# A change to a kernel

A Trainium2 kernel in Tile for eight cores. Each change is traced through the code before it is run; then its result is given, and at the end why.

## The inputs

From the reference program:

~~~python
D_MODEL = 1024
BATCH = 1
SEQ = 256
DEPTH = 2
CHUNK = 64
HEAD_DIM = 64
EPS = 1e-6
ATTN_HEADS = 8
ATTN_WIDTH = ATTN_HEADS * HEAD_DIM
LEFT_CHUNKS = 8
BAND_CHUNKS = LEFT_CHUNKS + 1
BAND_LEN = BAND_CHUNKS * CHUNK
MAX_REL = 128
REL_TABLE = MAX_REL + CHUNK
SSM_WIDTH = D_MODEL // 4
SSM_GROUP = 16
SSM_GROUPS = SSM_WIDTH // SSM_GROUP
SSM_STATE = 64
DT_MIN = 1e-3
DT_MAX = 1e-1
RET_HEADS = 4
RET_WIDTH = RET_HEADS * HEAD_DIM
ROPE_BASE = 10000.0
MIX_WIDTH = ATTN_WIDTH + SSM_WIDTH + RET_WIDTH
IN_WIDTH = 3 * ATTN_WIDTH + SSM_WIDTH + 4 * RET_WIDTH
N_GROUPS = 4
EXPERTS_PER_GROUP = 8
N_EXPERTS = N_GROUPS * EXPERTS_PER_GROUP
TOP_K = 2
EXPERT_FF = 256
kernel_name = "hybrid_streaming_encoder_hmoe"
~~~

The reference program's inputs, by name, type and shape, before any split over the cores:

~~~text
x: bfloat16 [1, 256, 1024]
c: bfloat16 [1, 1024]
norm1_g: bfloat16 [2, 1024]
norm2_g: bfloat16 [2, 1024]
w_ada: bfloat16 [2, 1024, 6144]
b_ada: bfloat16 [2, 6144]
w_in: bfloat16 [2, 1024, 2816]
attn_rel_bias: bfloat16 [2, 8, 192]
ssm_a_re: bfloat16 [2, 16, 64]
ssm_a_im: bfloat16 [2, 16, 64]
ssm_log_dt: bfloat16 [2, 16]
ssm_b_re: bfloat16 [2, 16, 64, 16]
ssm_b_im: bfloat16 [2, 16, 64, 16]
ssm_c_re: bfloat16 [2, 16, 16, 64]
ssm_c_im: bfloat16 [2, 16, 16, 64]
ssm_d: bfloat16 [2, 256]
ssm_w_glu: bfloat16 [2, 256, 256]
ssm_b_glu: bfloat16 [2, 256]
ret_gn_g: bfloat16 [2, 256]
w_out: bfloat16 [2, 1024, 1024]
moe_w_group: bfloat16 [2, 1024, 4]
moe_b_group: bfloat16 [2, 4]
moe_w_expert: bfloat16 [2, 1024, 32]
moe_b_expert: bfloat16 [2, 32]
moe_w_gate: bfloat16 [2, 32, 1024, 256]
moe_w_up: bfloat16 [2, 32, 1024, 256]
moe_w_down: bfloat16 [2, 32, 256, 1024]
final_g: bfloat16 [1024]
~~~

## The kernel

This version passes the check below. Parts that the changes do not touch are left out, as marked.

~~~python
import math
import numpy as np
import ml_dtypes
import concourse.bass as bass
from concourse import mybir
BF = mybir.dt.bfloat16
F32 = mybir.dt.float32
I32 = mybir.dt.int32
E = mybir.EngineType
A = mybir.ActivationFunctionType
O = mybir.AluOpType
X = mybir.AxisListType.X
# ... lines 13 to 15 left out
MAGIC = 12582912.0
C1 = 6.28125
C2 = 2.0 * math.pi - C1
# ... lines 19 to 38 left out
def _tables():
    bf = ml_dtypes.bfloat16
    ident = np.eye(128, dtype=np.float32)
    anti = ident[::-1].copy()
    ones = np.full((128, 128), 1.0 / 1024.0, np.float32)
# ... lines 44 to 67 left out
    lg = np.log1p(-np.exp2(-5.0 - np.arange(4)))
    dec = np.zeros((4, 128, 384), np.float32)
    for h in range(4):
        for j in range(128):
            for n in range(384):
                i, jj = (n, j) if n < 256 else (n - 128, j + 128)
                if i >= jj:
                    dec[h, j, n] = math.exp(lg[h] * (i - jj)) / 8.0
    return cst, sel.reshape(4, 512).astype(bf), dec.astype(bf)
def kernel(tc, ins, outs):
# ... lines 78 to 85 left out
    V, S, G, PE, SP = nc.vector, nc.scalar, nc.gpsimd, nc.tensor, nc.sync
    sync = mybir.DependencyInfo(mybir.DependencyClass.Sync, mybir.DependencyReason.DATA)
    def tt(o, a, b, op, e=None):
        return (e or V).tensor_tensor(out=o, in0=a, in1=b, op=op)
    def ts(o, a, s1, op0, s2=None, op1=None, e=None):
        kw = {} if op1 is None else dict(op1=op1)
        return (e or V).tensor_scalar(out=o, in0=a, scalar1=s1, scalar2=s2, op0=op0, **kw)
    def stt(o, a, s, b, op0, op1):
        return V.scalar_tensor_tensor(out=o, in0=a, scalar=s, in1=b, op0=op0, op1=op1)
# ... lines 95 to 99 left out
    ):
        def ps(dt=F32, name="ps"):
            return pm.tile([128, 512 if dt == F32 else 1024], dt, name=name, tag="ps")
# ... lines 103 to 106 left out
        h2k = [[kp.tile([128, 2, 512], BF, name=f"h2k{l}{j}") for j in range(2)] for l in range(2)]
        msk = [kp.tile([128, 2, 4], BF, name=f"msk{l}") for l in range(2)]
        cwk = [kp.tile([128, 2, 4], BF, name=f"cwk{l}") for l in range(2)]
        mrv = [[kp.tile([128, 8, 64], BF, name=f"mrv{l}{j}") for j in range(4)] for l in range(2)]
        hT1 = [[kp.tile([128, 4, 256], BF, name=f"hT1_{l}{j}") for j in range(2)] for l in range(2)]
        fin = [kp.tile([128, 2, 256], BF, name=f"fin{j}") for j in range(4)]
        shared = [t[:] for t in modp + yta + yts + ytr + sum(h2k, []) + msk + cwk + sum(mrv, []) + hT1[0] + hT1[1] + fin]
        with tc.collective(replica_groups=RG, shared_outs=shared, sems=len(shared)) as cc:
            nsem = [0]
            def xchg(dst, src, **kw):
                sem = cc.sems[nsem[0]]
                nsem[0] += 1
                inc = cc.remote_dma_broadcast_einops(dst, src, remote_sem=sem, **kw)
                cc.wait_inc(sem, inc, acquire=[dst])
            paced = []
            WINDOW = 4
            def pload(o, i):
                d = SP.dma_start(out=o, in_=i)
                if len(paced) >= WINDOW:
                    tc.add_manual_dep(d.ins, paced[-WINDOW].ins.name, sync, reason="pace")
                paced.append(d)
                return d
            ccol = kp.tile([128, 1], BF, name="ccol")
            SP.dma_start(out=ccol[:], in_=ins["c"][:, :].rearrange("o p -> p o"))
            wada = kp.tile([128, 6144], BF, name="wada", tag="wada")
            SP.dma_start(out=wada[:, 0:2048], in_=ins["w_ada"][0, :, 0:2048])
            xown = kp.tile([32, 1024], BF, name="xown")
            cst = kp.tile([128, 2304], BF, name="cst")
            SP.dma_start(out=cst[:, 0:256], in_=cst_d[:, 0:256])
            SP.dma_start(out=xown[:], in_=ins["x"][0, bass.ds(pid * 32, 32), :])
            rb = kp.tile([2, 192], BF, name="rb")
            bgl = kp.tile([1, 2, 256], BF, name="bgl")
            are = kp.tile([128, 2], BF, name="are")
            aim = kp.tile([128, 2], BF, name="aim")
            ldt = kp.tile([128, 2], BF, name="ldt")
            for g in range(2):
                G.dma_start(out=ldt[g * 64:(g + 1) * 64, :],
                            in_=bass.AP(ins["ssm_log_dt"][:, :].tensor, g, [[0, 64], [2, 2]]))
            G.dma_start(out=are[:], in_=ins["ssm_a_re"][:, :, :].rearrange("l g p -> (g p) l"))
            G.dma_start(out=aim[:], in_=ins["ssm_a_im"][:, :, :].rearrange("l g p -> (g p) l"))
# ... lines 147 to 152 stand in the diff
            onesrow = kp.tile([1, 32], BF, name="onesrow")
            V.memset(onesrow[:], 1.0)
            bbs = [kp.tile([128, 2, 32], BF, name=f"bb{l}") for l in range(2)]
            for l in range(2):
                V.memset(bbs[l][:], 0.0)
            cb = kp.tile([32, 2, 2, 128], BF, name="cb")
            V.memset(cb[:], 0.0)
            ident, ones = cst[:, 0:128], cst[:, 128:256]
# ... lines 161 to 180 left out
            plain = lambda o, i: SP.dma_start(out=o, in_=i)
            load_win(0, plain, range(2))
            rowsA = kp.tile([96, 128], BF, name="rowsA")
            SP.dma_start(out=rowsA[:], in_=ins["b_ada"][:, :].rearrange("l (j p) -> (l j) p", p=128))
            rowsB = kp.tile([40, 128], BF, name="rowsB")
            SP.dma_start(out=rowsB[0:16, :], in_=ins["norm1_g"][:, :].rearrange("l (j p) -> (l j) p", p=128))
            SP.dma_start(out=rowsB[16:32, :], in_=ins["norm2_g"][:, :].rearrange("l (j p) -> (l j) p", p=128))
            SP.dma_start(out=rowsB[32:40, :], in_=ins["final_g"][:].rearrange("(j p) -> j p", p=128))
            SP.dma_start(out=rb[:], in_=ins["attn_rel_bias"][:, :, :].rearrange("l h n -> (l h) n"))
# ... lines 190 to 193 left out
            dec = kp.tile([128, 384], BF, name="dec")
            gng = kp.tile([128, 2, 32], BF, name="gng")
            gnh = kp.tile([128, 2, 32], F32, name="gnh")
            mod = kp.tile([128, 96], F32, name="mod")
            bada = kp.tile([128, 96], F32, name="bada")
            gvec = kp.tile([128, 40], F32, name="gvec")
            scal = kp.tile([128, 4, 8], F32, name="scal")
# ... lines 201 to 206 stand in the diff
                    PE.matmul(p[:, j:j + 1], lhsT=w[:, (c0 % 48 + j) * 128:(c0 % 48 + j + 1) * 128],
                              rhs=cond[:], start=True, stop=True)
                m = kp.tile([128, n], F32, name=f"mods{i}")
                def go():
                    last = V.tensor_copy(m[:], p[:, 0:n])
                    xchg(modp[i][:], m[:], repeat="R p f -> S p R f")
                    return last
# ... lines 214 to 229 stand in the diff
                    S.activation(out=sq[:, 4 * j:4 * j + 4], in_=xT[:, 4 * j:4 * j + 4], func=A.Square)
                    for k in range(4 * j, 4 * j + 4):
                        PE.matmul(p[:, 0:32], lhsT=ones, rhs=sq[:, k, :], start=(k == 0), stop=(k == 7))
                if pre is not None:
                    pre()
                if nwarm:
                    warm(nwarm)
                m = wk.tile([128, 32], F32, name="nms")
                S.activation(out=m[:], in_=p[:, 0:32], func=A.Sqrt, bias=epst[:])
                xs = wk.tile([128, 8, 32], F32, name="nxs")
                r = wk.tile([128, 32], F32, name="nrs")
                rb_ = r[:].unsqueeze(1).to_broadcast([128, 4, 32])
                if r_first:
                    V.reciprocal(out=r[:], in_=m[:])
                    for j in range(2):
                        q = slice(4 * j, 4 * j + 4)
                        mark["x"] = tt(xs[:, q], xT[:, q], rb_, O.mult)
                    V.tensor_copy(rbx[:, 0:127], rb[:, 0:1].to_broadcast([2, 127]))
                    V.tensor_copy(rbx[:, 127:319], rb[:])
                    V.tensor_copy(rbx[:, 319:512], rb[:, 191:192].to_broadcast([2, 193]))
                    SP.dma_start(out=scr[:, :], in_=rbx[:])
                s, sh = scale_shift()
                sb = [s[:, 4 * j:4 * j + 4].unsqueeze(2).to_broadcast([128, 4, 32]) for j in range(2)]
                if not r_first:
                    for j in range(2):
                        q = slice(4 * j, 4 * j + 4)
                        tt(xs[:, q], xT[:, q], sb[j], O.mult)
                    mark["r"] = V.reciprocal(out=r[:], in_=m[:])
                if reload is not None:
                    S.activation(out=dmy[0:1, 1:2], in_=m[0:1, 0:1], func=reload, scale=0.0)
                qs = [slice(4 * j, 4 * j + 4) for j in range(2)]
                xr = [wk.tile([128, 4, 32], F32, name=f"nxr{j}") for j in range(2)]
# ... lines 262 to 277 stand in the diff
                    if l == 0:
                        mod_recv(0, 0, 16)
                    else:
                        mod_recv(2, 48, 16)
                    return make_scale(l, 0)
                h1b = [kp.tile([128, 4, 32], BF, name=f"h1b{l}{j}") for j in range(2)]
                last = norm(xT, ss, [t[:] for t in h1b], nwarm=(20 if l == 0 else 16), r_first=(l == 0), reload=reload, pre=pre)
                for j in range(2):
                    xchg(hT1[l][j][:], h1b[j][:], repeat="R p k t -> S p k (R t)")
                return last
            cosT, ssA, ssB = [], [], []
            def ssm_tables(l, extra=()):
                c2 = kp.tile([128, 512], BF, name=f"cosT{l}")
                s2 = kp.tile([128, 512], BF, name=f"sinA{l}")
                s3 = kp.tile([128, 512], BF, name=f"sinB{l}")
                jobs = [(o, s_, None) for o, s_ in extra] + [(c2[:, 0:256], 0.25, l), (s2[:, 0:256], 0.0, l)]
                fs, ks = [], []
                for i, (o, s_, l_) in enumerate(jobs):
                    n = 2 if l_ is None else 256
                    f = wk.tile([128, n], F32, name=f"scf{n}{i % 2}", tag=f"scf{n}{i % 2}")
                    if l_ is None:
                        ts(f[:], fr[:], s_, O.add)
                    else:
                        ts(f[:], trow, fr[:, l:l + 1], O.mult, s_, O.add)
                    fs.append(f)
                for i, (o, s_, l_) in enumerate(jobs):
                    n = 2 if l_ is None else 256
                    k_ = wk.tile([128, n], F32, name=f"sck{n}{i % 2}", tag=f"sck{n}{i % 2}")
                    ts(k_[:], fs[i][:], MAGIC, O.add, MAGIC, O.subtract)
                    ks.append(k_)
                for f, k_ in zip(fs, ks):
                    tt(f[:], f[:], k_[:], O.subtract)
                for f, (o, s_, l_) in zip(fs, jobs):
                    S.activation(out=o, in_=f[:], func=A.Sin, scale=TWO_PI)
                cosT.append(c2)
                ssA.append(s2)
                ssB.append(s3)
                def fin():
                    G.tensor_copy(c2[:, 256:512], c2[:, 0:256])
                    ts(s2[:, 256:512], s2[:, 0:256], -1.0, O.mult, e=G)
                    G.tensor_copy(s3[:, 0:256], s2[:, 0:256])
                    G.tensor_copy(s3[:, 256:512], s2[:, 0:256])
                return fin
            def ssm_weights(l):
# ... lines 322 to 324 left out
                ts(t1[:], br[:, l], wr[:, l:l + 1], O.mult)
                ts(t2[:], br[:, l], wi[:, l:l + 1], O.mult)
                for g in range(2):
                    q = slice(g * 64, (g + 1) * 64)
                    tt(bb[q, 0, g * 16:(g + 1) * 16], t1[q, 0, :], t2[q, 1, :], O.subtract)
                    tt(bb[q, 1, g * 16:(g + 1) * 16], t1[q, 1, :], t2[q, 0, :], O.add)
            def ssm_weights_t(l):
# ... lines 332 to 334 left out
                for j in range(2):
                    PE.transpose(p[0:32, j * 128:(j + 1) * 128], bb[:, j, :], ident)
# ... lines 337 to 339 left out
                for j in range(2):
                    PE.transpose(p[:, j * 32:(j + 1) * 32], cb[:, l, j, :], ident[0:32, 0:32])
                V.tensor_copy(cT[:, 0, :], p[:, 0:32])
                ts(cT[:, 1, :], p[:, 0:32], -1.0, O.mult)
                ts(cT[:, 2, :], p[:, 32:64], -1.0, O.mult)
                dg = kp.tile([32, 32], BF, name=f"dg{l}")
                ts(dg[:], ident[0:32, 0:32], dd[:, l:l + 1], O.mult)
                return bT, cT, dg
            def attn_bias(l):
# ... lines 349 to 351 left out
                b = kp.tile([128, 512], BF, name=f"bias{l}")
                tt(b[:], p[:], mask, O.add)
                return b
            S.activation(out=dmy[0:1, 0:1], in_=dmy[0:1, 1:2], func=A.Tanh)
            th = kp.tile([128, 1], F32, name="cth")
            S.activation(out=th[:], in_=ccol[:], func=A.Tanh, scale=0.5)
            cf = kp.tile([128, 1], F32, name="cf")
            ts(cf[:], ccol[:], 0.5, O.mult)
            stt(cond[:], th[:], 1.0, cf[:], O.add, O.mult)
            lamr, lami, dt = small("lamr"), small("lami"), small("dt")
# ... lines 362 to 372 stand in the diff
                    d = SP.dma_start(out=o, in_=i)
                    tc.add_manual_dep(d.ins, x.ins.name, sync, reason="behind the exchange")
                return ld
            load_win(0, behind(last), range(2, 5))
            SP.dma_start(out=cst[:, 256:512], in_=cst_d[:, 256:512])
            for j, nm in enumerate(("re", "im")):
                SP.dma_start(out=br[:, :, j, :], in_=ins["ssm_b_" + nm][:, :, :, :].rearrange("l g p c -> (g p) l c"))
            for j, nm in enumerate(("re", "im")):
                for g in range(2):
                    SP.dma_start(out=cb[g * 16:(g + 1) * 16, :, j, g * 64:(g + 1) * 64],
                                in_=ins["ssm_c_" + nm][:, g].rearrange("l c p -> c l p"))
            xT = kp.tile([128, 8, 32], F32, name="xT0")
            p = ps(BF)
            for k in range(8):
                PE.transpose(p[:, k * 32:(k + 1) * 32], xown[:, k * 128:(k + 1) * 128], ident[0:32, 0:32])
            V.tensor_copy(xT[:], p[:, 0:256].rearrange("p (k t) -> p k t", k=8))
            def rows_in():
# ... lines 390 to 408 stand in the diff
            SP.dma_start(out=hk[:], in_=bass.AP(scr[0:2, 0:384].tensor, 0, [[1, 128], [512, 2], [1, 384]]))
            SP.dma_start(out=dd[:], in_=ins["ssm_d"][:, :].rearrange("l p -> p l"))
            SP.dma_start(out=gng[:], in_=bass.AP(ins["ret_gn_g"][:, :].tensor, 0, [[0, 128], [32, 2], [1, 32]]))
            SP.dma_start(out=cst[:, 1152:1792], in_=cst_d[:, 1152:1792])
            SP.dma_start(out=dec[:], in_=dec_d[bass.ds(pid // 2, 1), :, :].rearrange("a p f -> p (a f)"))
            SP.dma_start(out=bgl[:], in_=ins["ssm_b_glu"][:, :].unsqueeze(0))
            SP.dma_start(out=cst[:, 1792:2304], in_=cst_d[:, 1792:2304])
            sn, cs = small("sn"), small("cs")
            ssm_tables(0, [(sn[:], 0.0), (cs[:], 0.25)])()
            S.activation(out=dmy[0:1, 3:4], in_=cs[0:1, 0:1], func=A.Exp, scale=0.0)
            G.tensor_scalar(out=gnh[:], in0=gng[:], scalar1=0.5, scalar2=None, op0=O.mult)
            tt(nr[:], rr[:], cs[:], O.mult)
            tt(ni[:], rr[:], sn[:], O.mult)
            ts(nr[:], nr[:], -1.0, O.add)
            t1_, t2_, t3_ = small("t1_"), small("t2_"), small("t3_")
            tt(t1_[:], ni[:], lami[:], O.mult)
            tt(wr[:], nr[:], lamr[:], O.mult)
            tt(t2_[:], ni[:], lamr[:], O.mult)
            tt(t3_[:], nr[:], lami[:], O.mult)
            tt(wr[:], wr[:], t1_[:], O.add)
            tt(wi[:], t2_[:], t3_[:], O.subtract)
            tt(wr[:], wr[:], den[:], O.mult)
            tt(wi[:], wi[:], den[:], O.mult)
            ssmw, bias = [], []
            wrt = kp.tile([128, 2, 8, 36], BF, name="wrt")
            rbb = kp.tile([1, 2, 36], BF, name="rbb")
            def load_router(l):
                pload(wrt[:, l, :, 0:4], ins["moe_w_group"][l].rearrange("(k p) f -> p k f", p=128))
                pload(wrt[:, l, :, 4:36], ins["moe_w_expert"][l].rearrange("(k p) f -> p k f", p=128))
            def load_wada(l, c0, n, after=None):
                for c in range(c0, c0 + n, 1024):
                    d = pload(wada[:, c:c + 1024], ins["w_ada"][l, :, c:c + 1024])
                    if after is not None:
# ... lines 442 to 453 left out
            def load_moe(l, after=None):
                ws = []
                for e in range(4):
# ... lines 457 to 460 left out
                    for k in (0, 4):
                        d = pload(gu[:, k:k + 4, 0, :], g_[:, k:k + 4, :])
                        if after is not None:
# ... lines 464 to 467 left out
                    ws.append((gu, d_))
# ... lines 469 to 472 left out
            SP.dma_start(out=rbb[:, :, 0:4], in_=ins["moe_b_group"][:, :].unsqueeze(0))
            SP.dma_start(out=rbb[:, :, 4:36], in_=ins["moe_b_expert"][:, :].unsqueeze(0))
            moew = load_moe(0)
            def mixers(l, hT, w, send):
# ... lines 477 to 492 left out
                if l == 0:
                    ssmw.append(ssm_weights_t(0))
                proj(pu, 32, 416, 4)
                if l == 0:
                    bias.append(attn_bias(0))
                bT, cT, dg = ssmw[l]
                u_ = wk.tile([32, 256], BF, name="u_")
                S.copy(out=u_[:], in_=pu[0:32, 0:256])
# ... lines 501 to 512 left out
                S.activation(out=q_[:], in_=pqk[0:64, 0:256], func=A.Copy, scale=0.125)
                b_ = wk.tile([128, 512], BF, name="b_", tag="b_")
                S.copy(out=b_[:], in_=pb[:])
                qr = wk.tile([64, 256], BF, name="qr")
                kr = wk.tile([64, 256], BF, name="kr")
                V.tensor_copy(k_[:], pqk[64:128, 0:256])
                tt(qr[:], r0[0:64, :], r1[0:64, :], O.add)
                tt(kr[:], r0[64:128, :], r1[64:128, :], O.add)
                ptm = ps(name="ptm")
                ptm3 = ptm[:].rearrange("p (i f) -> p i f", i=2)
                def token_major(i):
                    for k in range(8):
# ... lines 525 to 538 stand in the diff
                x0 = wk.tile([128, 512], BF, name="x0", tag="x0")
                x1 = wk.tile([128, 512], BF, name="x1", tag="x1")
                pz = ps(name="pzz")
                tt(z1[:, 256:512], b_[:, 0:256], ssA[l][:, 256:512], O.mult, e=G)
                tt(z0[:], b_[:], cosT[l][:], O.mult)
                tt(z1[:, 0:256], b_[:, 256:512], ssA[l][:, 0:256], O.mult)
                PE.matmul(pz[:, 0:256], lhsT=ident, rhs=z0[:, 0:256], start=True, stop=False)
                PE.matmul(pz[:, 256:512], lhsT=ident, rhs=z0[:, 256:512], start=False, stop=False)
                PE.matmul(pz[:, 0:256], lhsT=ident, rhs=z1[:, 0:256], start=False, stop=False)
                PE.matmul(pz[:, 256:512], lhsT=ident, rhs=z1[:, 256:512], start=False, stop=True)
                token_major(1)
                def scan(j):
                    c = slice(j * 256, (j + 1) * 256)
# ... lines 552 to 569 stand in the diff
                gg = wk.tile([128, 2, 32], F32, name="gg")
                tt(gg[:], vv[:, :, 128:160], gnh[:, l:l + 1, :].to_broadcast([128, 2, 32]), O.mult, e=G)
                tt(gt[:], gt[:], gg[:], O.mult, e=G)
                tt(gt[:], gt[:], gg[:], O.add, e=G)
                pyr = ps(name="pyr")
                PE.matmul(pyr[:, 0:64], lhsT=inn[:, 0:128], rhs=vv[:, 0, 64:128], start=True, stop=True)
                PE.matmul(pyr[:, 64:128], lhsT=inn[:, 128:256], rhs=vv[:, 0, 64:128], start=True, stop=False)
                PE.matmul(pyr[:, 64:128], lhsT=inn[:, 256:384], rhs=vv[:, 1, 64:128], start=False, stop=True)
                mv = wk.tile([128, 2, 2], F32, name="mv")
# ... lines 579 to 598 stand in the diff
                for j in range(1, 3):
                    PE.matmul(ppt[:, j * 128:(j + 1) * 128], lhsT=P_[:, j * 128:(j + 1) * 128], rhs=dgs[:, 1, :],
                              start=True, stop=True)
                py = ps(name="py")
                PE.matmul(py[0:32, 0:256], lhsT=dg[:], rhs=u_[:], start=True, stop=False)
                PE.matmul(py[0:32, 0:256], lhsT=cT[:, 2, :], rhs=x1[:, 0:256], start=False, stop=False)
                PE.matmul(py[0:32, 0:256], lhsT=cT[:, 0, :], rhs=x0[:, 0:256], start=False, stop=False)
                PE.matmul(py[0:32, 0:256], lhsT=cT[:, 2, :], rhs=x0[:, 256:512], start=False, stop=False)
                PE.matmul(py[0:32, 0:256], lhsT=cT[:, 1, :], rhs=x1[:, 256:512], start=False, stop=True)
                PT = wk.tile([128, 384], BF, name="PT")
                S.copy(out=PT[:], in_=ppt[:, 0:384])
                yr = wk.tile([128, 2, 32], F32, name="yr")
                for i in range(2):
                    stt(yr[:, i, :], pyr[:, i * 64:i * 64 + 32], mv[:, i, 0:1], gt[:, i, :], O.subtract, O.mult)
                yg = wk.tile([128, 2, 32], BF, name="yg")
                tt(yg[:], yr[:], rs[:].unsqueeze(2).to_broadcast([128, 2, 32]), O.mult)
# ... lines 615 to 618 left out
                for i in range(2):
                    PE.transpose(pyt[0:32, i * 128:(i + 1) * 128], yg[:, i, :], ident)
                ysT = wk.tile([32, 256], BF, name="ysT")
                S.activation(out=ysT[:], in_=py[0:32, 0:256], func=A.Gelu_apprx_tanh)
                send(1, ysT)
                ya = wk.tile([64, 256], BF, name="ya")
                S.copy(out=ya[:], in_=pya[0:64, 0:256])
# ... lines 626 to 630 left out
            for l in range(2):
                def send(j, src):
                    dst, h = ((yta, 4), (yts, 2), (ytr, 2))[j]
                    xchg(dst[l][:], src[:], rearrange="R (p h) (S t) -> S (R p) h t", sizes=dict(p=16, t=32, h=h))
# ... lines 635 to 639 left out
                def oproj(h, r_, last=False):
                    for m in range(8):
                        PE.matmul(po[:, m * 32:(m + 1) * 32], lhsT=wo[:, h, m * 128:(m + 1) * 128], rhs=r_,
                                  start=first[0], stop=(last and m == 7))
                        first[0] = False
                pg = ps(name="pg")
                for m in range(2):
                    PE.matmul(pg[:, m * 32:(m + 1) * 32], lhsT=bgl[:, l, m::2], rhs=onesrow[:], start=(m == 0), stop=False)
                ysh = wk.tile([128, 2, 32], F32, name="ysh")
                ts(ysh[:], ys[:], 0.5, O.mult)
# ... lines 650 to 656 left out
                S.activation(out=sg[:], in_=pg[:, 0:64], func=A.Tanh, scale=0.5)
                ys2 = wk.tile([128, 2, 32], BF, name="ys2")
                stt(ys2[:], sg[:].rearrange("p (a b) -> p a b", a=2), 1.0, ysh[:], O.add, O.mult)
                S.activation(out=dmy[0:1, 0:1], in_=sg[0:1, 0:1], func=A.Sqrt, scale=0.0)
                for h in range(2):
# ... lines 662 to 669 stand in the diff
                    g1 = mod[:, l * 48 + 16 + 4 * j: l * 48 + 20 + 4 * j].unsqueeze(2).to_broadcast([128, 4, 32])
# ... lines 671 to 718 stand in the diff
                PE.matmul(pp[:, 4:8], lhsT=full, rhs=msk[l][:, 0, :], start=False, stop=False)
                PE.matmul(pp[:, 8:12], lhsT=full, rhs=msk[l][:, 0, :], start=False, stop=False)
                PE.matmul(pp[:, 8:12], lhsT=full, rhs=msk[l][:, 1, :], start=False, stop=True)
                warm(6)
                sl = wk.tile([128, 8], F32, name="sl")
                tt(sl[:], pp[:, 0:8], mk8, O.mult)
                oh = wk.tile([128, 2, 4, CAP], BF, name="oh")
                for h in range(2):
                    tt(oh[:, h], slot.rearrange("p (e c) -> p e c", e=4),
                       sl[:, h * 4:h * 4 + 4].unsqueeze(2).to_broadcast([128, 4, CAP]), O.is_equal)
                ov = wk.tile([128, 1], F32, name="ov")
# ... lines 730 to 743 stand in the diff
                        for k in range(2 * j, 2 * j + 2):
                            PE.matmul(pgt[j][:, (k % 2) * 256:(k % 2 + 1) * 256],
                                      lhsT=h2k[l][k // 4][:, h, (k % 4) * 128:(k % 4 + 1) * 128],
                                      rhs=oh[:, h].rearrange("p e c -> p (e c)"),
                                      start=(h == 0 and k % 2 == 0), stop=(h == 1 and k % 2 == 1))
                hc = [wk.tile([128, 2, 256], BF, name=f"hc{j}", tag=("b_", "z0", "z1", "z")[j]) for j in range(4)]
                for j in range(4):
# ... lines 751 to 753 left out
                    else:
                        S.copy(out=o, in_=i_)
# ... lines 756 to 762 left out
                def scatter_matrix():
                    for h in range(2):
                        tt(woh[:, h], oh[:, h], cwk[l][:, h, :].unsqueeze(2).to_broadcast([128, 4, CAP]), O.mult, e=G)
# ... lines 766 to 768 left out
                    for a in range(2):
                        for h in range(2):
                            PE.transpose(pot[:, (a * 2 + h) * 128:(a * 2 + h + 1) * 128],
                                         woh[:, h, 2 * a:2 * a + 2, :].rearrange("p e c -> p (e c)"), ident)
                    for a in range(2):
                        S.copy(out=ohT[:, a, :].rearrange("p (s h q) -> p h s q", s=8, h=2),
                               in_=pot[:, a * 256:(a + 1) * 256].rearrange("p (h s q) -> p h s q", h=2, s=8))
                def gate_up(e):
# ... lines 777 to 786 left out
                    S.activation(out=a0[:], in_=pgu[:, 0:128], func=A.Silu)
# ... lines 788 to 797 left out
                def y_evac(py2, a):
                    y_ = [wk.tile([128, 512], BF, name=f"yy{a}{n}", tag=("x0", "x1", "scf2560", "sck2560")[a * 2 + n]) for n in range(2)]
                    V.tensor_copy(y_[0][:], py2[0][:])
                    S.copy(out=y_[1][:], in_=py2[1][:])
# ... lines 802 to 808 left out
                def overflow(es, acc):
                    ovw = wk.tile([128, 2, 4], F32, name="ovw")
                    ts(ovw[:].rearrange("p h e -> p (h e)"), sl[:], float(CAP) + 0.5, O.is_gt)
                    tt(ovw[:], ovw[:], cwk[l][:], O.mult)
                    if es[0] == 0:
                        for a in range(2):
                            pz = ps(BF, name="pz")
                            for k in range(4):
                                for h in range(2):
                                    PE.transpose(pz[:, (k * 2 + h) * 128:(k * 2 + h + 1) * 128],
                                                 h2k[l][a][:, h, k * 128:(k + 1) * 128], ident)
# ... lines 820 to 846 left out
                if l == 0:
                    ssmw.append(ssm_weights_t(1))
                    bias.append(attn_bias(1))
# ... lines 850 to 865 left out
                for j in range(4):
                    msrc = wk.tile([128, 2, 8, 32], BF, name=f"msrc{j}", tag=f"msrc{j % 2}", bufs=2)
                    for k in range(2):
                        m = 2 * j + k
                        src = acc[j][:, k * 256:(k + 1) * 256].rearrange("p (s t) -> p s t", s=8)
                        if j % 2 == 0:
                            ts(msrc[:, k], src, mod[:, g2o + m:g2o + m + 1], O.mult)
                        else:
                            last = S.activation(out=msrc[:, k], in_=src, func=A.Copy, scale=mod[:, g2o + m:g2o + m + 1])
                    xchg(mrv[l][j][:].rearrange("p r (k t) -> p r k t", k=2), msrc[:], rearrange="R p k S t -> S p R k t")
                if l == 0:
                    go()
                    def pl2(o, i):
                        d = pload(o, i)
                        tc.add_manual_dep(d.ins, last.ins.name, sync, reason="behind the exchange")
                    load_win(1, pl2, range(5, 9))
                    load_wada(1, 2048, 2048)
                S.activation(out=dmy[0:1, 2:3], in_=msrc[0:1, 1, 0, 0:1], func=A.Sqrt, scale=0.0)
                for j in range(2):
                    pz = ps(name="pz")
                    for i in range(2):
                        for r in range(8):
                            PE.matmul(pz[:, i * 64:(i + 1) * 64], lhsT=ident, rhs=mrv[l][2 * j + i][:, r, :],
                                      start=(i == 0 and r == 0), stop=(i == 1 and r == 7))
                    tt(xT2[:, 4 * j:4 * j + 4, :], pz[:, 0:128].rearrange("p (k t) -> p k t", k=4), xT1[:, 4 * j:4 * j + 4, :], O.add)
                xT = xT2
                if l == 0:
                    send_h1(1, xT)
# ... lines 894 to 897 left out
            sq = wk.tile([128, 8, 32], BF, name="nsq")
            yb = kp.tile([128, 8, 32], BF, name="yb")
            pn = ps(name="pn")
            pys = [ps(BF, name=f"pys{j}") for j in range(2)]
            for j in range(2):
                q = slice(4 * j, 4 * j + 4)
                S.activation(out=sq[:, q], in_=xT[:, q], func=A.Square)
                tt(yb[:, q], xT[:, q], gvec[:, 32 + 4 * j:36 + 4 * j].unsqueeze(2).to_broadcast([128, 4, 32]), O.mult)
                for k in range(4 * j, 4 * j + 4):
                    PE.matmul(pn[0:32, 0:1], lhsT=sq[:, k, :], rhs=ones[:, 0:1], start=(k == 0), stop=(k == 7))
                for k in range(4):
                    PE.transpose(pys[j][0:32, k * 128:(k + 1) * 128], yb[:, 4 * j + k, :], ident)
            rf = wk.tile([32, 2], F32, name="rf")
            S.activation(out=rf[:, 0:1], in_=pn[0:32, 0:1], func=A.Sqrt, bias=epst[0:32, :])
            V.reciprocal(out=rf[:, 1:2], in_=rf[:, 0:1])
            yo = [kp.tile([32, 256], BF, name=f"yo{j}") for j in range(4)]
            for j in (0, 2, 1, 3):
                src = pys[j // 2][0:32, (j % 2) * 256:(j % 2 + 1) * 256]
                if j < 2:
                    ts(yo[j][:], src, rf[:, 1:2], O.mult)
                else:
# ... lines 919 to 922 stand in the diff
~~~

## The check

Each version is built for the chip and then run in the instruction-level simulator with its race detector on. The run must end, and the outputs must be finite and agree with the reference within bounds. A version can fail by a data race, a semaphore race, a deadlock, NaN or inf, wrong values, a read of memory that it has not written, or a refusal by the build. The simulator fills memory that was never written with NaN and refuses most reads of bytes that still belong to an earlier tile. Tile gives a tile its slot at its first write; tiles of one tag take their slots in the order in which the code first writes them, while other ready work may be reordered; a deadlock over slots is found when the kernel is built. The race detector takes semaphore waits and drains, with what follows from them, as order. Queue order serves between TensorE's matmuls and transposes, except in the row-tile case below; on another engine it does not order a compute instruction's write after an earlier compute instruction's read, whatever the distance. It also counts as data races, when nothing orders them, two engines on one PSUM bank and 32-partition quadrant, reads included; two matmuls from different row tiles of one tiling mode into one bank and quadrant; and two Pool instructions in which different Q7 cores both read or both write the same 16 partitions, the cores being counted from each operand's start partition. A wait on an engine's compute instruction covers its earlier compute instructions. Most reads of SBUF or PSUM bytes last written under another tensor's name are refused, padding included.

## Change 1, to the kernel above

~~~diff
--- before.py
+++ after.py
@@ -147,6 +147,8 @@
             dmy = kp.tile([128, 4], F32, name="dmy")
             epst = kp.tile([128, 1], F32, name="epst")
             V.memset(dmy[:], 0.0)
+            econ = kp.tile([128, 2], F32, name="econ")
+            G.memset(econ[:], math.e)
             V.memset(epst[:], EPS)
             nhalf = kp.tile([128, 2], F32, name="nhalf")
             V.memset(nhalf[:], -0.5)
@@ -201,6 +203,10 @@
             cond = kp.tile([128, 1], BF, name="cond")
             small = lambda nm: kp.tile([128, 2], F32, name=nm)
             mark = {}
+            fills = []
+            def fill():
+                if fills:
+                    next(fills[0], None)
             def mod_send(i, w, c0, n):
                 p = ps(name="pmod")
                 for j in range(n):
@@ -214,16 +220,19 @@
                 return go
             def mod_recv(i, c0, n):
                 V.tensor_reduce(out=mod[:, c0:c0 + n], in_=modp[i][:].rearrange("p r j -> p j r"), axis=X, op=O.add)
+                fill()
                 tt(mod[:, c0:c0 + n], mod[:, c0:c0 + n], bada[:, c0:c0 + n], O.add)
+                fill()
             def make_scale(l, which):
                 sc = mod[:, l * 48 + which * 24 + 8: l * 48 + which * 24 + 16]
                 stt(scal[:, l * 2 + which, :], sc, 1.0, gvec[:, which * 16 + l * 8: which * 16 + l * 8 + 8], O.add, O.mult)
+                fill()
                 return scal[:, l * 2 + which, :], mod[:, l * 48 + which * 24: l * 48 + which * 24 + 8]
             def warm(n):
                 pw = ps(name="pw")
                 for i in range(n):
                     PE.matmul(pw[:, 0:256], lhsT=ident, rhs=cst[:, 0:256], start=(i == 0), stop=(i == n - 1))
-            def norm(xT, scale_shift, outs_bf, out_f=None, nwarm=0, r_first=False, reload=A.Exp, pre=None):
+            def norm(xT, scale_shift, outs_bf, nwarm=0, r_first=False, reload=A.Exp, pre=None):
                 sq = wk.tile([128, 8, 32], BF, name="nsq")
                 p = ps(name="pn")
                 for j in range(2):
@@ -262,16 +271,13 @@
                 shb = [sh[:, q].unsqueeze(2).to_broadcast([128, 4, 32]) for q in qs]
                 for j in range(2):
                     tt(xr[j][:], xs[:, qs[j]], sb[j] if r_first else rb_, O.mult)
-                if out_f is None:
-                    for j in range(2):
-                        last = tt(outs_bf[j], xr[j][:], shb[j], O.add)
-                    return last
+                    fill()
                 for j in range(2):
                     last = tt(outs_bf[j], xr[j][:], shb[j], O.add)
-                for j in range(2):
-                    tt(xr[j][:], xr[j][:], shb[j], O.add, e=(G if j else V))
-                for j in range(2):
-                    tt(out_f[:, qs[j]], xr[j][:], outs_bf[j], O.subtract, e=(G if j else V))
+                    fill()
+                if fills:
+                    for _ in fills.pop():
+                        pass
                 return last
             def send_h1(l, xT, reload=A.Exp, pre=None):
                 def ss():
@@ -362,11 +368,8 @@
             nr, ni, den, wr, wi, t0 = (small(n) for n in ("nr", "ni", "den", "wr", "wi", "t0"))
             ar, ai, rr, kk, fr = (small(n) for n in ("ar", "ai", "rr", "kk", "fr"))
             go = mod_send(0, wada, 0, 16)
-            S.activation(out=dt[:], in_=ldt[:], func=A.Exp)
-            V.tensor_copy(lamr[:], are[:])
-            tt(ar[:], lamr[:], dt[:], O.mult)
-            S.activation(out=rr[:], in_=ar[:], func=A.Exp)
             S.activation(out=dmy[0:1, 0:1], in_=epst[0:1, 0:1], func=A.Sqrt, scale=0.0)
+            G.tensor_tensor(out=dt[:], in0=econ[:], in1=ldt[:], op=O.pow)
             last = go()
             def behind(x):
                 def ld(o, i):
@@ -390,19 +393,30 @@
                 pT = ps(BF)
                 PE.transpose(pT[:, 0:96], rowsA[:], ident[0:96, 0:96])
                 PE.transpose(pT[:, 96:136], rowsB[:], ident[0:40, 0:40])
+                V.tensor_copy(lamr[:], are[:])
+                tt(ar[:], lamr[:], dt[:], O.mult)
+                G.tensor_tensor(out=rr[:], in0=econ[:], in1=ar[:], op=O.pow)
                 V.tensor_copy(bada[:], pT[:, 0:96])
                 V.tensor_copy(gvec[:], pT[:, 96:136])
+            def fill_ops():
                 V.tensor_copy(lami[:], aim[:])
                 tt(den[:], lamr[:], lamr[:], O.mult)
+                yield
                 tt(ai[:], lami[:], dt[:], O.mult)
+                yield
+                ts(kk[:], ai[:], 1.0 / (2 * math.pi), O.mult)
+                yield
+                ts(kk[:], kk[:], MAGIC, O.add, MAGIC, O.subtract)
                 tt(t0[:], lami[:], lami[:], O.mult)
-                ts(kk[:], ai[:], 1.0 / (2 * math.pi), O.mult)
+                yield
+                stt(fr[:], kk[:], -C1, ai[:], O.mult, O.add)
+                yield
+                stt(fr[:], kk[:], -C2, fr[:], O.mult, O.add)
                 tt(den[:], den[:], t0[:], O.add)
-                ts(kk[:], kk[:], MAGIC, O.add, MAGIC, O.subtract)
+                yield
+                ts(fr[:], fr[:], 1.0 / (2 * math.pi), O.mult)
                 V.reciprocal(out=den[:], in_=den[:])
-                stt(fr[:], kk[:], -C1, ai[:], O.mult, O.add)
-                stt(fr[:], kk[:], -C2, fr[:], O.mult, O.add)
-                ts(fr[:], fr[:], 1.0 / (2 * math.pi), O.mult)
+            fills.append(fill_ops())
             last = send_h1(0, xT, reload=A.Sin, pre=rows_in)
             load_win(0, behind(mark["x"]), range(5, 9))
             SP.dma_start(out=cst[:, 512:1152], in_=cst_d[:, 512:1152])
@@ -525,14 +539,16 @@
                         PE.matmul(ptm[:, i * 256:i * 256 + 160], lhsT=rhs(k)[:, i * 128:(i + 1) * 128],
                                   rhs=w[:, k, 256:416], start=(k == 0), stop=(k == 7))
                 token_major(0)
-                pin = ps(name="pin")
-                PE.matmul(pin[:, 0:256], lhsT=kr[:, 0:128], rhs=qr[:], start=True, stop=True)
-                PE.matmul(pin[:, 256:384], lhsT=kr[:, 128:256], rhs=qr[:, 128:256], start=True, stop=True)
                 pssc = ps(name="psc")
                 PE.matmul(pssc[:, 0:128], lhsT=ident, rhs=bias[l][:, 0:128], start=True, stop=False)
                 PE.matmul(pssc[:, 0:128], lhsT=q_[:, 0:128], rhs=k_[:, 0:128], start=False, stop=True)
                 PE.matmul(pssc[:, 256:512], lhsT=ident, rhs=bias[l][:, 256:512], start=True, stop=False)
                 PE.matmul(pssc[:, 256:512], lhsT=q_[:, 128:256], rhs=k_[:], start=False, stop=True)
+                pin = ps(name="pin")
+                PE.matmul(pin[:, 0:256], lhsT=kr[:, 0:128], rhs=qr[:], start=True, stop=True)
+                PE.matmul(pin[:, 256:384], lhsT=kr[:, 128:256], rhs=qr[:, 128:256], start=True, stop=True)
+                innf = wk.tile([128, 384], BF, name="innf")
+                S.copy(out=innf[:], in_=pin[:, 0:384])
                 z0 = wk.tile([128, 512], BF, name="z0", tag="z0")
                 z1 = wk.tile([128, 512], BF, name="z1", tag="z1")
                 z = wk.tile([128, 512], BF, name="z", tag="z")
@@ -552,18 +568,18 @@
                     V.tensor_tensor_scan(out=z[:, c], data0=rr[:, l:l + 1].to_broadcast([128, 256]),
                                          data1=pz[:, c], initial=0.0, op0=O.mult, op1=O.add)
                 inn = wk.tile([128, 384], BF, name="inn")
-                tt(inn[:], pin[:, 0:384], dec[:], O.mult)
+                tt(inn[:], innf[:], dec[:], O.mult, e=G)
                 mx = wk.tile([128, 2], F32, name="mx")
                 V.reduce_max(out=mx[:, 0:1], in_=pssc[:, 0:128], axis=X, negate=True)
                 V.reduce_max(out=mx[:, 1:2], in_=pssc[:, 256:512], axis=X, negate=True)
+                P_ = wk.tile([128, 384], BF, name="P_")
+                sm = wk.tile([128, 2], F32, name="sm")
+                S.activation(out=P_[:, 0:128], in_=pssc[:, 0:128], func=A.Exp, bias=mx[:, 0:1], accum_out=sm[:, 0:1])
+                S.activation(out=P_[:, 128:384], in_=pssc[:, 256:512], func=A.Exp, bias=mx[:, 1:2], accum_out=sm[:, 1:2])
                 vv = wk.tile([128, 2, 160], BF, name="vv")
                 S.copy(out=vv[:], in_=ptm3[:, :, 0:160])
                 gt = wk.tile([128, 2, 32], F32, name="gt")
                 S.activation(out=gt[:], in_=ptm3[:, :, 128:160], func=A.Tanh, scale=0.5)
-                P_ = wk.tile([128, 384], BF, name="P_")
-                sm = wk.tile([128, 2], F32, name="sm")
-                S.activation(out=P_[:, 0:128], in_=pssc[:, 0:128], func=A.Exp, bias=mx[:, 0:1], accum_out=sm[:, 0:1])
-                S.activation(out=P_[:, 128:384], in_=pssc[:, 256:512], func=A.Exp, bias=mx[:, 1:2], accum_out=sm[:, 1:2])
                 S.activation(out=dmy[0:1, 0:1], in_=epst[0:1, 0:1], func=A.Gelu_apprx_tanh, scale=0.0)
                 scan(0)
                 tt(x1[:, 0:256], z[:, 0:256], ssB[l][:, 0:256], O.mult, e=G)
@@ -579,20 +595,20 @@
                 st6 = [wk.tile([128, 6], F32, name=f"st6{i}") for i in range(2)]
                 vr = wk.tile([128, 2], F32, name="vr")
                 rs = wk.tile([128, 2], F32, name="rs")
-                for i in range(2):
-                    V.bn_stats(out=st6[i][:], in_=pyr[:, i * 64:(i + 1) * 64])
+                scan(1)
                 dgs = wk.tile([128, 2, 128], BF, name="dgs")
                 V.reciprocal(out=sm[:], in_=sm[:])
                 for i in range(2):
-                    V.bn_aggr(out=mv[:, i, :], in_=st6[i][:])
+                    V.bn_stats(out=st6[i][:], in_=pyr[:, i * 64:(i + 1) * 64])
                 for i in range(2):
                     ts(dgs[:, i, :], ident, sm[:, i:i + 1], O.mult)
+                for i in range(2):
+                    V.bn_aggr(out=mv[:, i, :], in_=st6[i][:])
+                tt(x0[:], z[:], cosT[l][:], O.mult)
                 ts(vr[:], mv[:, :, 1], EPS, O.add)
                 G.tensor_tensor(out=rs[:], in0=vr[:], in1=nhalf[:], op=O.pow)
-                scan(1)
                 warm(4)
                 msend = mod_send(1 + 2 * l, wada, 16 + 48 * l, 32)
-                tt(x0[:], z[:], cosT[l][:], O.mult)
                 tt(x1[:, 256:512], z[:, 256:512], ssB[l][:, 256:512], O.mult)
                 ppt = ps(name="ppt")
                 PE.matmul(ppt[:, 0:128], lhsT=P_[:, 0:128], rhs=dgs[:, 0, :], start=True, stop=True)
@@ -662,8 +678,20 @@
                     oproj(6 + h, yr[:, h, :])
                 for h in range(2):
                     oproj(4 + h, ys2[:, h, :], last=(h == 1))
-                warm(5)
                 mod_recv(1 + 2 * l, 16 + 48 * l, 32)
+                s_, sh_ = make_scale(l, 1)
+                shh = wk.tile([128, 8], BF, name="shh")
+                shl = wk.tile([128, 8], BF, name="shl")
+                V.tensor_copy(shh[:], sh_)
+                tt(shl[:], sh_, shh[:], O.subtract)
+                pc = ps(name="pc")
+                PE.matmul(pc[0:32, 0:36], lhsT=onesrow[:], rhs=rbb[:, l, :], start=True, stop=False)
+                for hl in (shh, shl):
+                    for k in range(8):
+                        PE.matmul(pc[0:32, 0:36], lhsT=hl[:, k:k + 1].to_broadcast([128, 32]), rhs=wrt[:, l, k, :],
+                                  start=False, stop=(hl is shl and k == 7))
+                pcs = wk.tile([32, 36], F32, name="pcs")
+                S.copy(out=pcs[:], in_=pc[0:32, 0:36])
                 xT1 = kp.tile([128, 8, 32], F32, name=f"x1T{l}")
                 qs = [slice(4 * j, 4 * j + 4) for j in range(2)]
                 for j in range(2):
@@ -671,48 +699,84 @@
                     tt(xT1[:, qs[j]], po[:, 128 * j:128 * j + 128].rearrange("p (k t) -> p k t", k=4), g1, O.mult)
                 for j in range(2):
                     tt(xT1[:, qs[j]], xT1[:, qs[j]], xT[:, qs[j]], O.add)
-                h2l = kp.tile([128, 8, 32], BF, name=f"h2l{l}")
+                sq = wk.tile([128, 8, 32], BF, name="nsq")
+                pn = ps(name="pn")
+                for j in range(2):
+                    S.activation(out=sq[:, qs[j]], in_=xT1[:, qs[j]], func=A.Square)
+                    for k in range(4 * j, 4 * j + 4):
+                        PE.matmul(pn[:, 0:32], lhsT=ones, rhs=sq[:, k, :], start=(k == 0), stop=False)
+                        PE.matmul(pn[:, 32:33], lhsT=sq[:, k, :].unsqueeze(1).to_broadcast([128, 4, 32]), rhs=ones[:, 0:1], start=False, stop=(k == 7))
+                xs = wk.tile([128, 8, 32], F32, name="nxs")
+                xh = wk.tile([128, 8, 32], BF, name="xh")
+                xl = wk.tile([128, 8, 32], BF, name="xl")
+                for j in range(2):
+                    tt(xs[:, qs[j]], xT1[:, qs[j]], s_[:, qs[j]].unsqueeze(2).to_broadcast([128, 4, 32]), O.mult)
+                for j in range(2):
+                    V.tensor_copy(xh[:, qs[j]], xs[:, qs[j]])
+                for j in range(2):
+                    tt(xl[:, qs[j]], xs[:, qs[j]], xh[:, qs[j]], O.subtract, e=(G if j else V))
+                m = wk.tile([128, 33], F32, name="nmr")
+                S.activation(out=m[:], in_=pn[:, 0:33], func=A.Sqrt, bias=epst[:])
+                r = wk.tile([128, 33], F32, name="nrr")
+                V.reciprocal(out=r[:], in_=m[:])
+                S.activation(out=dmy[0:1, 1:2], in_=m[0:1, 0:1], func=A.Exp, scale=0.0)
+                pr = ps(name="pr")
+                for k in range(8):
+                    PE.matmul(pr[0:32, 0:36], lhsT=xh[:, k, :], rhs=wrt[:, l, k, :], start=(k == 0), stop=False)
+                for k in range(8):
+                    PE.matmul(pr[0:32, 0:36], lhsT=xl[:, k, :], rhs=wrt[:, l, k, :], start=False, stop=(k == 7))
                 h2b = kp.tile([128, 8, 32], BF, name=f"h2b{l}")
-                norm(xT1, lambda: make_scale(l, 1), [h2b[:, 0:4], h2b[:, 4:8]], h2l, nwarm=8)
+                xr = [wk.tile([128, 4, 32], F32, name=f"nxr{j}") for j in range(2)]
+                rb_ = r[:, 0:32].unsqueeze(1).to_broadcast([128, 4, 32])
+                shb = [sh_[:, q].unsqueeze(2).to_broadcast([128, 4, 32]) for q in qs]
+                tt(xr[0][:], xs[:, qs[0]], rb_, O.mult)
+                lg = wk.tile([32, 36], F32, name="lg")
+                stt(lg[:], pr[0:32, 0:36], r[0:32, 32:33], pcs[:], O.mult, O.add)
+                tt(xr[1][:], xs[:, qs[1]], rb_, O.mult)
+                gm = wk.tile([32, 8], F32, name="gm")
+                V.reduce_max(out=gm[:, 0:1], in_=lg[:, 0:4], axis=X)
+                tt(h2b[:, qs[0]], xr[0][:], shb[0], O.add)
+                mk = wk.tile([32, 4], F32, name="mk")
+                ts(mk[:], lg[:, 0:4], gm[:, 0:1], O.is_ge, -1.0, O.add)
+                tt(h2b[:, qs[1]], xr[1][:], shb[1], O.add)
+                em = wk.tile([32, 4, 8], F32, name="em")
+                stt(em[:], mk[:].unsqueeze(2).to_broadcast([32, 4, 8]), 1e30,
+                    lg[:, 4:36].rearrange("p (g e) -> p g e", g=4), O.mult, O.add)
+                em2 = em[:].rearrange("p g e -> p (g e)")
+                ts(gm[:, 1:2], gm[:, 0:1], -1.0, O.mult)
+                m8 = wk.tile([32, 8], F32, name="m8")
+                V.max(out=m8[:], in_=em2)
+                pk = ps(BF, name="pk")
+                for k in range(8):
+                    PE.transpose(pk[0:32, k * 128:(k + 1) * 128], h2b[:, k, :], ident)
+                h2t = [wk.tile([32, 512], BF, name=f"h2t{j}") for j in range(2)]
+                mks = kp.tile([32, 32], BF, name=f"mks{l}")
+                ts(mks[:], em2, m8[:, 1:2], O.is_ge)
+                xchg(msk[l][:], mks[:], rearrange="R (h p) (S e) -> S (R p) h e", sizes=dict(p=16, e=4))
+                ts(gm[:, 4:5], m8[:, 0:1], -1.0, O.mult)
+                warm(14)
+                ge = wk.tile([32, 4], F32, name="ge")
+                ee = wk.tile([32, 32], F32, name="ee")
+                S.copy(out=h2t[0][:], in_=pk[0:32, 0:512])
+                xchg(h2k[l][0][:], h2t[0][:], repeat="R (h p) f -> S (R p) h f", sizes=dict(p=16))
+                S.copy(out=h2t[1][:], in_=pk[0:32, 512:1024])
+                xchg(h2k[l][1][:], h2t[1][:], repeat="R (h p) f -> S (R p) h f", sizes=dict(p=16))
+                S.activation(out=ge[:], in_=lg[:, 0:4], func=A.Exp, bias=gm[:, 1:2], accum_out=gm[:, 2:3])
+                S.activation(out=ee[:], in_=em2, func=A.Exp, bias=gm[:, 4:5])
+                S.activation(out=dmy[0:1, 2:3], in_=ee[0:1, 0:1], func=A.Silu, scale=0.0)
+                cw = wk.tile([32, 32], F32, name="cw")
+                stt(cw[:], em2, m8[:, 1:2], ee[:], O.is_ge, O.mult)
+                V.reduce_sum(out=gm[:, 3:4], in_=cw[:], axis=X)
+                tt(gm[:, 3:4], gm[:, 3:4], gm[:, 2:3], O.mult)
+                V.reciprocal(out=gm[:, 3:4], in_=gm[:, 3:4])
+                cwb = kp.tile([32, 32], BF, name=f"cwb{l}")
+                ts(cwb[:], cw[:], gm[:, 3:4], O.mult)
+                xchg(cwk[l][:], cwb[:], rearrange="R (h p) (S e) -> S (R p) h e", sizes=dict(p=16, e=4))
                 if l == 0:
                     wada = kp.tile([128, 6144], BF, name="wada", tag="wada")
                     win.append(kp.tile([128, 8, 448], BF, name="win", tag="win"))
                     load_wada(1, 0, 2048)
                     load_win(1, pload, range(5))
-                pr = ps(name="pr")
-                for k in range(8):
-                    PE.matmul(pr[0:32, 0:36], lhsT=h2b[:, k, :], rhs=wrt[:, l, k, :], start=(k == 0), stop=False)
-                pk = ps(BF, name="pk")
-                for k in range(8):
-                    PE.transpose(pk[0:32, k * 128:(k + 1) * 128], h2b[:, k, :], ident)
-                h2t = [wk.tile([32, 512], BF, name=f"h2t{j}") for j in range(2)]
-                PE.matmul(pr[0:32, 0:36], lhsT=onesrow[:], rhs=rbb[:, l, :], start=False, stop=False)
-                for k in range(8):
-                    PE.matmul(pr[0:32, 0:36], lhsT=h2l[:, k, :], rhs=wrt[:, l, k, :], start=False, stop=(k == 7))
-                gm = wk.tile([32, 8], F32, name="gm")
-                V.reduce_max(out=gm[:, 0:1], in_=pr[0:32, 0:4], axis=X)
-                mk = wk.tile([32, 4], F32, name="mk")
-                ts(mk[:], pr[0:32, 0:4], gm[:, 0:1], O.is_ge, -1.0, O.add)
-                em = wk.tile([32, 4, 8], F32, name="em")
-                stt(em[:], mk[:].unsqueeze(2).to_broadcast([32, 4, 8]), 1e30,
-                    pr[0:32, 4:36].rearrange("p (g e) -> p g e", g=4), O.mult, O.add)
-                em2 = em[:].rearrange("p g e -> p (g e)")
-                m8 = wk.tile([32, 8], F32, name="m8")
-                V.max(out=m8[:], in_=em2)
-                mks = kp.tile([32, 32], BF, name=f"mks{l}")
-                ts(mks[:], em2, m8[:, 1:2], O.is_ge)
-                xchg(msk[l][:], mks[:], rearrange="R (h p) (S e) -> S (R p) h e", sizes=dict(p=16, e=4))
-                warm(14)
-                for j in range(2):
-                    S.copy(out=h2t[j][:], in_=pk[0:32, j * 512:(j + 1) * 512])
-                    xchg(h2k[l][j][:], h2t[j][:], repeat="R (h p) f -> S (R p) h f", sizes=dict(p=16))
-                ts(gm[:, 1:2], gm[:, 0:1], -1.0, O.mult)
-                ts(gm[:, 4:5], m8[:, 0:1], -1.0, O.mult)
-                ge = wk.tile([32, 4], F32, name="ge")
-                S.activation(out=ge[:], in_=pr[0:32, 0:4], func=A.Exp, bias=gm[:, 1:2], accum_out=gm[:, 2:3])
-                ee = wk.tile([32, 32], F32, name="ee")
-                S.activation(out=ee[:], in_=em2, func=A.Exp, bias=gm[:, 4:5])
-                S.activation(out=dmy[0:1, 2:3], in_=ee[0:1, 0:1], func=A.Silu, scale=0.0)
                 mk8 = msk[l][:].rearrange("p h e -> p (h e)")
                 pp = ps(name="pp")
                 PE.matmul(pp[:, 0:8], lhsT=tri, rhs=mk8, start=True, stop=False)
@@ -730,14 +794,6 @@
                 V.reduce_max(out=ov[:], in_=pp[:, 8:12], axis=X)
                 ovi = wk.tile([128, 1], I32, name="ovi")
                 ts(ovi[:], ov[:], float(CAP) + 0.5, O.is_gt)
-                cw = wk.tile([32, 32], F32, name="cw")
-                stt(cw[:], em2, m8[:, 1:2], ee[:], O.is_ge, O.mult)
-                V.reduce_sum(out=gm[:, 3:4], in_=cw[:], axis=X)
-                tt(gm[:, 3:4], gm[:, 3:4], gm[:, 2:3], O.mult)
-                V.reciprocal(out=gm[:, 3:4], in_=gm[:, 3:4])
-                cwb = kp.tile([32, 32], BF, name=f"cwb{l}")
-                ts(cwb[:], cw[:], gm[:, 3:4], O.mult)
-                xchg(cwk[l][:], cwb[:], rearrange="R (h p) (S e) -> S (R p) h e", sizes=dict(p=16, e=4))
                 pgt = [ps(name=f"pgt{j}") for j in range(4)]
                 for j in range(4):
                     for h in range(2):
@@ -919,4 +975,4 @@
                     S.activation(out=yo[j][:], in_=src, func=A.Copy, scale=rf[:, 1:2])
             for j in (0, 2, 1, 3):
                 xchg(fin[j][:], yo[j][:], repeat="R (p h) f -> S (R p) h f", sizes=dict(p=16))
-                SP.dma_start(out=out[0].rearrange("(q h) f -> q h f", h=2)[:, :, 256 * j:256 * j + 256], in_=fin[j][:])
+                (SP if j < 2 else S).dma_start(out=out[0].rearrange("(q h) f -> q h f", h=2)[:, :, 256 * j:256 * j + 256], in_=fin[j][:])
~~~

### Trace

1. Hunks in the diff's order.
   - `econ` [128,2] F32 in `kp`, memset by Pool.
   - `fills`/`fill()`, with calls in `mod_recv`, `make_scale` and `norm`.
   - `norm` loses `out_f`.
   - `dt` and `rr` become Pool `pow`; `lamr`, `ar`, `rr` move into `rows_in`; the rest becomes the generator `fill_ops`.
   - Mixers: `psc` before `pin`; `innf` [128,384] BF copied by ScalarE; `inn` on Pool; P_ before `vv`; `scan(1)` and the `x0` multiply earlier.
   - MoE: the norm is inlined, with new tiles shh, shl, pcs, xh, xl, nmr, nrr, lg and banks pc, pn (column 32 added); `h2l` goes.
   - The `cw`/`cwk` exchange and the `wada`/`win` reloads move.
   - Two output DMAs move to the ScalarE queue.

2. `G.tensor_tensor(out=dt[:], in0=econ[:], in1=ldt[:], op=O.pow)`. `econ` is written whole by `G.memset`, and `ldt` by two DMAs on partitions 0-63 and 64-127. All operands are in SBUF, as Pool needs, and all start at partition 0, so each core keeps its own 16 partitions. Base e gives exp(ldt), and base e to `ar` gives exp(lamr*dt). The F32 exponent error is about |x| times 1e-7. This closes.

3. Does every value of the generator exist before it is read? In `norm` the order is `pre()` (rows_in: lamr, ar, rr, bada, gvec), then `scale_shift()`, where `mod_recv` makes the first `fill()`. Seven segments stand between six yields:
   - lami and den=lamr²;
   - ai;
   - kk=ai/2π;
   - kk rounded, with t0;
   - fr by C1;
   - fr by C2, with den+t0;
   - fr/2π, with the reciprocal.

   The calls number 2 + 1 + 2 + 2 = 7, and `for _ in fills.pop()` drains any remainder. `fr`, `den` and `lami` are next read after `send_h1(0, ...)`, so the writes precede them in the trace. After the pop the list is empty and `fill()` does nothing. Within the chain each read follows its write. Closed by `fills.pop()`.

4. `norm` without `out_f`: the printed callers are `send_h1`, which uses keywords, and the removed MoE call. `mark["r"]` was also set by that MoE call at l=0; now it is first set in `send_h1(1, ...)`, where `r_first` is False. No printed line reads `mark["r"]`. A reader, if any, lies in left-out lines, so nothing rests on it.

5. Mixers. `pin` columns 0:256 and 256:384 are both written, and `S.copy(out=innf[:], in_=pin[:, 0:384])` reads only those. The second `start=True` clears bits of a group that is already complete, and nothing accumulates on it afterwards. Then `tt(innf, dec, e=G)` has only SBUF operands, which answers the rule that Pool cannot touch PSUM. The extra bf16 rounding is about 2^-9 relative before another bf16 store, which is small.

6. Do the moved vector lines form a cycle? `scan(1)` needs `pz[:, 256:512]` and `rr`; the bn_stats need `pyr`, which needs `inn` and `vv`. `vv` and `gt` on ScalarE now follow the two Exp instructions, which need `mx` from VectorE. VectorE runs the maxima and scan(0) before scan(1), without waiting for `vv`. So ScalarE waits for mx, then PE waits for vv and inn, then VectorE waits for pyr: one direction only. `tt(x0[:], z[:], ...)` follows both scans, and the py matmuls come later.

   Banks in first-write order are ptm, psc, pin, pz, pyr, pw, pmod, ppt, py. The release of pin or pz needs no tile first written after it; psc is freed by the Exps, behind the copy of pin on ScalarE, and ptm by vv/gt, behind both, with `token_major(1)` behind the pz matmuls on PE. pin is released earlier than before. No slot cycle appears.

7. Inlined norm, bank `pn`. At k=0 `pn[:, 0:32]` has `start=True` with M=128, so by the Trainium skill's PSUM page the bits of the whole 2 KiB bank on all four quadrants are cleared. Then `pn[:, 32:33]` with `start=False` finds its bit clear and overwrites. For k=1..7 both columns sets accumulate, and column 32 is never cleared again. Its lhsT `sq[:, k, :].unsqueeze(1).to_broadcast([128, 4, 32])` has 128 columns, so partition p receives the mean square of token p%32. The first group carries no stop flag, and the same page says `last_mm` has no observable effect. The Sqrt reads `pn[:, 0:33]`, all written. `r[0:32, 32:33]` is therefore the per-token factor on partitions 0-31, equal to `r[:, 0:32]` along the free axis.

   A repeated-step stationary operand encodes as step/count pairs, with dim 0 the partitions. Step 0 also lies within the column-step range the skill gives for fast weight load.

8. Bank `pc`: the bias matmul opens with start=True on 0:32 x 0:36, then 16 matmuls with lhsT `hl[:, k:k+1].to_broadcast([128, 32])`, k=0..7 for shh then shl. The result is b + Σ sh·W on each token row. `sh_` is mod columns l*48+24..+32, inside the 16+48l..48+48l just received, so it is written. The K=1 and K=128 operands both start at row 0, and PE order serves.

   Bank `pr`: 8 matmuls of xh, then 8 of xl, with one start. `stt(lg, pr, r[0:32,32:33], pcs, mult, add)` has one PSUM input, an F32 scalar and one SBUF tensor starting in the same quadrant. Value: r·Σ(xs·W) + Σ(sh·W) + b, which equals the old logits since h = xs·r + sh. Are the split errors worse? xh+xl keeps about 16 bits, as h2b+h2l did. This closes.

9. Router tail. `mk` and `em` now read `lg` instead of `pr`; `gm[:, 0:1]` precedes `gm[:, 1:2]`, and `gm[:, 4:5]` follows `m8`. `ge` and `ee` follow those biases; `cw` follows `ee`; `gm[:, 3:4]` multiplies `gm[:, 2:3]`, the Exp's accumulator. `pk` transposes read `h2b` after both halves are written. Columns 5:8 of gm are unread.

   The exchange order is msk, h2k0, h2k1, cwk as before, so `nsem` gives each buffer the same semaphore on all cores. Does cwk now wait on anything from a peer? Its sources are local, and its destination is per layer, so no remote overwrite arises.

10. Tags and PSUM slots in the MoE part. `nsq`, `nxs`, `nxr0/1` keep the shapes of norm's tiles, and norm's earlier readers precede. First-write order of banks is pc, pn, pr, pk, pw, pp, pw, pgt. pc is released by pcs, pn by the Sqrt, pr by lg, pk by the two copies. lg needs pcs and r, both from banks written earlier. No release waits for a later bank.

    SBUF adds under 2.5 KiB per buffer copy and drops 1 KiB of `h2l`; the total cannot be formed from the printed lines.

11. `wada`/`win` reloads come after the cwk exchange. The old wada's printed reader on this path is `mod_send(1, ...)` inside the mixers, already traced. `load_wada(1, 0, 2048)` still precedes `go()` at the layer's end. The pacing dependency points only backwards.

12. Output DMAs: `(SP if j < 2 else S)`. ScalarE may issue HWDGE DMAs; no cast or transpose is added. The column ranges 256*j are disjoint. All `yo` activations precede the loop in the code and need only `rf` and `pys`, so a ScalarE wait on `fin[2]` does not have to precede this core's own `yo[3]`.

13. Weighing. The riskiest new access is column 32 of `pn`, written with no start of its own. It closes on `start=(k == 0)` of `pn[:, 0:32]` issued just before it over all four quadrants. The remaining doubts are acceptance of the broadcast stationary operand, unseen uses of `mark["r"]`, and the space total. None yields a failure in the printed lines, so the forecast is a pass.

Verdict before the run: it passes the check (chance of passing: 82 in 100).

### Result

The version was refused by the build.

~~~text
AssertionError: matmul: the stationary operand (lhsT) lowers to [[256, 128], [0, 4], [1, 32]], which must be a [K, M] pattern with exactly one free dimension (got 3 dims including the partition dim); slice or rearrange lhsT so its free dims merge (the compiler back end: "RHS AP can only have one free dimension")
~~~

## Trying a fix

Step 7 found the three-dimensional operand and passed it as step/count pairs. The message prints them for `sq[:, k, :].unsqueeze(1).to_broadcast([128, 4, 32])`: [256, 128] partitions, then [0, 4] and [1, 32], which cannot merge. Only `r[0:32, 32:33]` uses that column, so plain `sq[:, k, :]` suffices, with Sqrt and reciprocal narrowed likewise.

~~~diff
--- before.py
+++ after.py
@@ -702,9 +702,10 @@
                 sq = wk.tile([128, 8, 32], BF, name="nsq")
                 pn = ps(name="pn")
+                pnt = ps(name="pnt")
                 for j in range(2):
                     S.activation(out=sq[:, qs[j]], in_=xT1[:, qs[j]], func=A.Square)
                     for k in range(4 * j, 4 * j + 4):
-                        PE.matmul(pn[:, 0:32], lhsT=ones, rhs=sq[:, k, :], start=(k == 0), stop=False)
-                        PE.matmul(pn[:, 32:33], lhsT=sq[:, k, :].unsqueeze(1).to_broadcast([128, 4, 32]), rhs=ones[:, 0:1], start=False, stop=(k == 7))
+                        PE.matmul(pn[:, 0:32], lhsT=ones, rhs=sq[:, k, :], start=(k == 0), stop=(k == 7))
+                        PE.matmul(pnt[0:32, 0:1], lhsT=sq[:, k, :], rhs=ones[:, 0:1], start=(k == 0), stop=(k == 7))
                 xs = wk.tile([128, 8, 32], F32, name="nxs")
                 xh = wk.tile([128, 8, 32], BF, name="xh")
@@ -717,7 +718,9 @@
                     tt(xl[:, qs[j]], xs[:, qs[j]], xh[:, qs[j]], O.subtract, e=(G if j else V))
                 m = wk.tile([128, 33], F32, name="nmr")
-                S.activation(out=m[:], in_=pn[:, 0:33], func=A.Sqrt, bias=epst[:])
+                S.activation(out=m[0:32, 32:33], in_=pnt[0:32, 0:1], func=A.Sqrt, bias=epst[0:32, :])
+                S.activation(out=m[:, 0:32], in_=pn[:, 0:32], func=A.Sqrt, bias=epst[:])
                 r = wk.tile([128, 33], F32, name="nrr")
-                V.reciprocal(out=r[:], in_=m[:])
+                V.reciprocal(out=r[0:32, 32:33], in_=m[0:32, 32:33])
+                V.reciprocal(out=r[:, 0:32], in_=m[:, 0:32])
                 S.activation(out=dmy[0:1, 1:2], in_=m[0:1, 0:1], func=A.Exp, scale=0.0)
                 pr = ps(name="pr")
~~~

Each lhsT now has one free dimension of 32, the form the final norm already uses with `ones[:, 0:1]`. The separate `pnt` bank keeps both groups complete with their own start and stop. It adds one PSUM tile, released by a Sqrt that needs only `sq`, so no slot cycle is expected. The single-dimension broadcasts in `pc`, the SBUF total and a hidden second fault remain as risks, none of them strong. Chance of passing: 77 in 100.

The patched version passed the check.

The 32 columns before the run are those of `sq[:, k, :]`; the other lhsT, `ones`, keeps its 128. The pass confirms that one free dimension on the stationary operand is accepted and that the broadcasts of `hl` build; the patched version was not run on a chip. The patch cures the fault and keeps the deferred router scaling. It gives up the shared `pn` bank and the single Sqrt and reciprocal, for one more PSUM tile and two more small instructions. No run tested the separate bank `pnt` alone, so its need is not proven.

## Why change 1 failed

The deciding rule comes from the build's own message: a stationary operand is a [K, M] pattern, with one free dimension after the partitions. A repeat of step 0 ahead of a run of step 1 cannot be merged into that. Before the change no such matmul stood here: `norm` passed the squares as the moving operand against `ones`, and the per-token sum of the final norm used the plain `sq[:, k, :]`.

On a chip. The build refuses this version, so no program exists and nothing reaches a chip.

The trace in hindsight. Step 7 passed the operand with "A repeated-step stationary operand encodes as step/count pairs, with dim 0 the partitions. Step 0 also lies within the column-step range". It took a general operand description and a fast-weight-load range as permission for two free dimensions on lhsT; neither says that. Writing out the [step, count] list would have shown the extra dimension.

Printed contrast existed: as lhsT, `ones`, `hl[:, k:k + 1].to_broadcast([128, 32])` and, in the final norm, `sq[:, k, :]` each have one free dimension, and the transpose operand from `woh` is first flattened by `rearrange("p e c -> p (e c)")`. Step 13 named operand acceptance as a doubt, then set it aside; its "None yields a failure in the printed lines" is false, since the refused matmul is printed.

Step 3's count holds: 2 + 1 + 2 + 2 = 7 fills. Step 8's broadcast of `hl` stands unchanged in the patched version. Step 7's account of the bits of column 32 follows the PSUM page but decided nothing; that layout was not run.

To carry over. When a change gives a matmul a broadcast or sliced lhsT, write out its [step, count] list and check that everything after the partition dimension merges into one free dimension; a step-0 repeat ahead of a step-1 run does not.
